# A change to a kernel

A Trainium2 kernel in raw Bass. Each change is traced through the code before it is run; then its result is given, and at the end why.

## The inputs

From the reference program:

~~~python
D_MODEL = 1024
BATCH = 1
SEQ = 256
DEPTH = 2
GRID_W = 64
CTX_LEN = 256
N_MIXERS = 2
Q_BLOCK = 128
NORM_EPS = 1e-6
ROPE_THETA = 10000.0
N_MOD = 6
MLA_HEADS = 8
MLA_Q_RANK = 384
MLA_KV_RANK = 256
MLA_NOPE_DIM = 128
MLA_ROPE_DIM = 64
MLA_V_DIM = 128
GQA_HEADS = 8
GQA_KV_HEADS = 2
GQA_GROUP = GQA_HEADS // GQA_KV_HEADS
GQA_HEAD_DIM = 128
PEER_HEADS = 8
PEER_N_KEYS = 128
PEER_N_EXPERTS = PEER_N_KEYS * PEER_N_KEYS
PEER_KEY_DIM = 256
PEER_HALF_DIM = PEER_KEY_DIM // 2
PEER_TOPK = 16
PEER_CHUNK = 128
kernel_name = 'hybrid_mla_gqa_peer_dit'
_drawn_inputs = setup_inputs
def setup_inputs(seed: int = 0) -> dict:
    key = jax.random.key(seed)
    ks = jax.random.split(key, 64)
    counter = [0]
    def nrm(shape, scale):
        k = ks[counter[0]]
        counter[0] += 1
        return jax.random.normal(k, shape, jnp.float32) * scale
    def gain(n):
        return 1.0 + nrm((n,), 0.02)
    d = D_MODEL
    inp = {
        'x': nrm((BATCH, SEQ, d), 1.0),
        'c': nrm((BATCH, d), 1.0),
        'ctx': nrm((BATCH, CTX_LEN, d), 1.0),
        'c_ctx': nrm((d,), 1.0),
    }
    for i in range(DEPTH):
        pre = 'l%d_' % i
        inp[pre + 'ada_w'] = nrm((d, N_MOD * d), 0.5 * d ** -0.5)
        inp[pre + 'ada_b'] = nrm((N_MOD * d,), 0.01)
        inp[pre + 'norm_mix'] = gain(d)
        inp[pre + 'norm_ffn'] = gain(d)
        if i % N_MIXERS == 0:
            inp[pre + 'mla_w_in'] = nrm((d, MLA_Q_RANK + MLA_KV_RANK + MLA_ROPE_DIM), d ** -0.5)
            inp[pre + 'mla_q_norm'] = gain(MLA_Q_RANK)
            inp[pre + 'mla_w_uq'] = nrm((MLA_Q_RANK, MLA_HEADS * (MLA_NOPE_DIM + MLA_ROPE_DIM)), MLA_Q_RANK ** -0.5)
            inp[pre + 'mla_kv_norm'] = gain(MLA_KV_RANK)
            inp[pre + 'mla_w_ukv'] = nrm((MLA_KV_RANK, MLA_HEADS * (MLA_NOPE_DIM + MLA_V_DIM)), MLA_KV_RANK ** -0.5)
            inp[pre + 'mla_w_o'] = nrm((MLA_HEADS * MLA_V_DIM, d), (MLA_HEADS * MLA_V_DIM) ** -0.5)
        else:
            inp[pre + 'gqa_w_qkv'] = nrm((d, (GQA_HEADS + 2 * GQA_KV_HEADS) * GQA_HEAD_DIM), d ** -0.5)
            inp[pre + 'gqa_q_norm'] = gain(GQA_HEAD_DIM)
            inp[pre + 'gqa_k_norm'] = gain(GQA_HEAD_DIM)
            inp[pre + 'gqa_w_o'] = nrm((GQA_HEADS * GQA_HEAD_DIM, d), (GQA_HEADS * GQA_HEAD_DIM) ** -0.5)
        inp[pre + 'peer_w_query'] = nrm((d, PEER_HEADS * PEER_KEY_DIM), d ** -0.5)
        inp[pre + 'peer_k1'] = nrm((PEER_HEADS, PEER_N_KEYS, PEER_HALF_DIM), PEER_HALF_DIM ** -0.5)
        inp[pre + 'peer_k2'] = nrm((PEER_HEADS, PEER_N_KEYS, PEER_HALF_DIM), PEER_HALF_DIM ** -0.5)
        inp[pre + 'peer_u'] = nrm((PEER_N_EXPERTS, d), d ** -0.5)
        inp[pre + 'peer_v'] = nrm((PEER_N_EXPERTS, d), 1.0)
    inp['norm_out'] = gain(d)
    return inp
def setup_inputs(seed=0):
    import zlib
    import numpy as np
    out = dict(_drawn_inputs(seed))
    spreads = {}
    factors = {'l0_norm_mix': 4.983,
     'l0_mla_q_norm': 7.521,
     'l0_mla_kv_norm': 4.278,
     'l1_ada_b': 2.704,
     'l1_norm_mix': 8.0,
     'l1_gqa_q_norm': 8.0,
     'l1_gqa_k_norm': 8.0,
     'norm_out': 7.697,
     'l1_norm_ffn': 6.757}
    for name, (base, spread) in spreads.items():
        noise = np.random.default_rng([zlib.crc32(name.encode()), seed]).standard_normal(out[name].shape)
        drawn = base * np.exp(spread * noise) if base else spread * noise
        out[name] = __import__('jax').numpy.asarray(drawn.astype(out[name].dtype))
    for name, factor in factors.items():
        out[name] = (out[name] * factor).astype(out[name].dtype)
    return out
~~~

## The kernel

This version passes the check below. Parts that the changes do not touch are left out, as marked.

~~~python
import math
from contextlib import ExitStack
import numpy as np
import concourse.bass as bass
from concourse import mybir
F32, BF16, U32, I32 = mybir.dt.float32, mybir.dt.bfloat16, mybir.dt.uint32, mybir.dt.int32
ALU = mybir.AluOpType
ACT = mybir.ActivationFunctionType
AX = mybir.AxisListType
P = 128
D = 1024
KD = D // P
CTX, SEQ = 256, 256
TOK = CTX + SEQ
NC = TOK // P
CC = CTX // P
EPS = 1e-6
H = 8
NOPE, ROPE = 128, 64
QR, KVR = 384, 256
# ... lines 21 to 65 left out
class Kernel:
# ... lines 67 to 69 left out
    def sem(self, name):
        self.names += 1
        handle = self.nc.alloc_semaphore(name=f"{name}_{self.names}")
        self.phase_sems.append(handle)
        return handle
# ... lines 75 to 84 left out
    def build(self):
        nc = self.nc
        with ExitStack() as ctx:
            self.ctx = ctx
            sb = lambda n, s, d=F32: ctx.enter_context(nc.sbuf_tensor(n, s, d))
# ... lines 90 to 92 left out
            turned = sb("hT", [P, KD * TOK])
# ... lines 94 to 105 left out
    def ada_load_rows(self, layer, i, rows, eng, loaded):
        bias = self.ada_columns(self.dram["ada_b"][layer:layer + 1, :], i)
        for s in range(NQ):
            eng.dma_start(rows[s * Q:s * Q + 2], bias[s].broadcast_to([2, 512])).then_inc(loaded, 16)
# ... lines 110 to 123 left out
    def places(self):
        v = self.view
        A, X, S = self.arena, self.aux, self.small
# ... lines 127 to 148 left out
        self.cs, self.cs_late = v(X, 3584, KD, Q), v(X, 4992, KD, Q)
        self.gcol = v(S, 0, 5)
        self.ident2 = S[:, 8:72]
        self.iota = S[:, 72:88]
        self.iota_i = v(S, 88, TOPK, dtype=I32)
        self.idx = v(S, 104, 4, TOPK, dtype=I32)
# ... lines 155 to 162 stand in the diff
        self.posi = v(S, 440, 2, TOPK, dtype=U32)
        self.sel = v(S, 472, 2, TOPK)
# ... lines 165 to 171 stand in the diff
        self.gkT, self.gV = v(A, 24576, GKV, TOK), v(A, 25600, NC, GKV * P)
        self.w_kv = v(A, 27648, KD, 512)
        self.probs_g, self.pT_g = v(A, 27648, 2, TOK), v(A, 28672, 2, TOK)
        self.qT_g = v(A, 29696, 2, H, P)
        self.w_q_half = [v(A, 2 * D * at, KD, 512) for at in (10, 7)]
        self.w_o_half = [v(A, 2 * D * at, H // 2, D) for at in (2, 4)]
        self.M1, self.M0 = S[:, 312:344], S[:, 576:640]
# ... lines 179 to 182 left out
        self.tables = v(hc, D, 4, 2 * P)
        self.o_g, self.o_late = v(hc, 0, 2, P), v(hc, 0, H, P)
# ... lines 185 to 191 stand in the diff
    def mod_line(self, layer, kd, seg):
        at = layer * MODW + seg * D
        return self.modd[kd:kd + 1, at:at + D]
# ... lines 195 to 221 left out
    def trunk(self):
        nc, d, v, sem = self.nc, self.dram, self.view, self.sem
        self.places()
        self.ring_places()
        x, h, hT_at, bank, ident = self.x, self.h, self.hT_at, self.bank, self.ident
# ... lines 227 to 232 left out
        rope_rows_ctx = v(self.aux, 3328, CC, 2 * ROPE)
# ... lines 234 to 236 left out
        probs_ctx, pT_ctx = v(self.aux, 3840, CC, CTX), v(self.aux, 4352, CC, CTX)
# ... lines 238 to 240 left out
        kn_lat = self.qk[:, 1024:1536]
        h_lat = h[:, CC * D:]
# ... lines 243 to 250 stand in the diff
        steps = LAYERS * ADA_ROUNDS * KD
        self.modd = nc.dram_tensor("mod_rows", (2, LAYERS * MODW), F32, kind="Internal").ap()
# ... lines 253 to 268 left out
        ident_loaded, x_ctx_loaded, c_loaded, silu_done, cs_zero, ada_used, gains_loaded, bank_taken, rows_done, stored = (
            sem(n) for n in ("ident_loaded", "x_ctx_loaded", "c_loaded", "silu_done", "cs_zero", "ada_used", "gains_loaded", "bank_taken", "rows_done", "stored"))
        ada_loaded = [sem(f"ada_loaded{i}") for i in range(8)]
        rows_loaded = [sem(f"bias_loaded{i}") for i in range(2)]
        ctx_rows_loaded = sem("ctx_rows_loaded")
        rstd0_done, m_done, m0_copied, x_lat_loaded, nt_moved = (sem(n) for n in ("rstd0_done", "m_done", "m0_copied", "x_lat_loaded", "nt_moved"))
        w_in_loaded = [sem(f"w_in_loaded{i}") for i in range(2)]
        small_loaded, w_uv_loaded, rope_lat_loaded = (sem(n) for n in ("small_loaded", "w_uv_loaded", "rope_lat_loaded"))
# ... lines 277 to 290 stand in the diff
        iota_done, token, idx_ready, top_ready, gate_done = (sem(n) for n in ("iota_done", "token", "idx_ready", "top_ready", "gate_done"))
        gathered = [sem(f"gathered{i}") for i in range(16)]
        slots_free, dots_done, gelu_done, gate_ready, gid_done, diag_ready, acc_free = (
            sem(n) for n in ("slots_free", "dots_done", "gelu_done", "gate_ready", "gid_done", "diag_ready", "acc_free"))
        chain, warmed, part_used, acc_copied, closed = sem("chain"), sem("warmed"), sem("part_used"), sem("acc_copied"), sem("closed")
        kv_loaded, gqa_loaded, rows1_loaded = (
# ... lines 297 to 306 stand in the diff
            return (2 + hd % 4) if lat else hd % 4
        def head_turn(hd, lat):
# ... lines 309 to 328 left out
        def a_count(c, half):
            return CC * half + c + 1 if c < CC else 2 * c + half + 1
# ... lines 331 to 354 left out
        def raw_of(i):
            what = RAW[i]
            keys = not isinstance(what, str)
            chunk = what if keys else 2 if what[0] == "q" else 3
            return keys, chunk, GKV if keys else 4
# ... lines 360 to 363 left out
        with nc.Block() as block:
            @block.sync
            def _(sp):
# ... lines 367 to 385 left out
                sp.dma_start(x[:, 0:CC], d["tokens"][:, 0:CC]).then_inc(x_ctx_loaded, 16)
# ... lines 387 to 438 left out
                sp.dma_start(self.rope_rows, d["rope_rows"][:, CC:]).then_inc(rope_lat_loaded, 16)
                for j in range(2, 7):
                    job(j)
                sp.wait_ge(v_done, 8)
# ... lines 443 to 466 left out
                for kd in range(2):
                    sp.dma_start(self.mod_rows1[16 * kd:16 * kd + 16, :], self.modd[kd, MODW:MODW + 2 * D].rearrange("(r n) -> r n", n=P)).then_inc(gqa_loaded, 16)
                sp.dma_start(self.gain_g, d["gain_g"].broadcast_to([P, 2 * P]).rearrange("p (a b) -> p a b", a=2)).then_inc(gqa_loaded, 16)
                sp.dma_start(self.rope_g, d["rope_g"][:, CC:]).then_inc(gqa_loaded, 16)
# ... lines 471 to 481 left out
                sp.wait_ge(z_ready, 2)
                for i, seg in enumerate((G_A, SC_F)):
                    sp.dma_start(self.ffn_rows1[i], self.mod_row(1, LAT, seg)).then_inc(rows1_loaded, 16)
                sp.wait_ge(raw_done, 2)
# ... lines 486 to 494 left out
                sp.wait_ge(raw_done, 7)
# ... lines 496 to 498 left out
                sp.wait_ge(ptr_done, 8)
# ... lines 500 to 503 left out
                sp.wait_ge(added, NC + CC)
# ... lines 505 to 508 left out
                for ready, (i, at, width) in enumerate(((0, 0, D), (1, 0, D // 2), (1, D // 2, D // 2))):
                    sp.wait_ge(out_ready, ready + 1)
                    sp.dma_start(self.out[0, i * P:(i + 1) * P, at:at + width], h[:, (CC + i) * D + at:(CC + i) * D + at + width]).then_inc(out_stored, 16)
                sp.wait_ge(out_stored, 48)
# ... lines 513 to 519 stand in the diff
                def store_rows(r):
                    pool.wait_ge(rows_done, r + 1)
# ... lines 522 to 544 left out
                for n in range(SLOTS):
# ... lines 546 to 562 left out
                    if pos == 11 and prior is not None and n >= 64 and prior < 64:
                        pool.wait_ge(hf_ready, NC)
                    elif prior is not None and n >= FIRST * TOPK and prior < FIRST * TOPK and pos in (10, 11, 7, 8):
                        pool.wait_ge(raw_done, 9)
# ... lines 567 to 572 left out
                    elif pos == IN_ROWS:
                        pool.wait_ge(nt_done, 2 * NC)
                    elif pos == 11:
                        pool.wait_ge(hf_ready, CC)
                    elif pos >= 12:
                        pool.wait_ge(hf_ready, NC + CC)
                    elif pos < 4:
                        pool.wait_ge(y_done, 3 + pos)
# ... lines 581 to 584 left out
                    elif pos < 10:
                        pool.wait_ge(a_done, 2 * NC)
                    else:
                        pool.wait_ge(hf_ready, NC)
# ... lines 589 to 593 left out
            def _(pe):
                def ada(n):
# ... lines 596 to 598 left out
                    self.ada_products(bank[0], n % KD, ada_slot(n), self.cs if n < 40 else self.cs_late).then_inc(ada_used, 1)
# ... lines 600 to 631 left out
                def k_proj(hd, lat, b):
                    wk_head = head_views(hd, lat)[1]
                    width = TOK if lat else CTX
# ... lines 635 to 1136 left out
                pe.wait_ge(hf_ready, 2)
                transposes(1, h, (bank[6], bank[7]), ft_done)
                pe.wait_ge(ft_copied, 4)
# ... lines 1140 to 1182 left out
                        fill.run(2 * (n * NG + g) + 1)
            @block.scalar
# ... lines 1185 to 1191 stand in the diff
                def row_copies(c, banks, done, copied, count):
                    for q in range(2):
                        act.wait_ge(done, count + q + 1)
                        nc.scalar.copy(hT_at(slice(4 * q, 4 * q + 4), c * P, P), banks[q][:].rearrange("p (a b) -> p a b", a=4)).then_inc(copied, 1)
                def an_squares(c, banks, junk):
                    act.wait_ge(a_done, a_count(c, 0))
                    if c:
                        act.wait_ge(asq_done, 2 * c)
                    nc.scalar.activation(junk[:, 0:QR], banks[0][:, 0:QR], ACT.Square, accum_out=assq[:, c, 0:1]).then_inc(asq_done, 1)
# ... lines 1201 to 1208 stand in the diff
                    nc.scalar.mul(an[:, QR:QR + KVR], banks[1][:, 0:KVR], arstd[:, c, 1:2]).then_inc(an_scaled, 1)
                def first_rows(kd, stage):
                    cs = slice(CC * kd, CC * kd + CC)
                    if stage == 0:
                        act.wait_ge((x_ctx_loaded, x_lat_loaded)[kd], 16)
# ... lines 1214 to 1221 stand in the diff
                            nc.scalar.mul(h[:, c * D:(c + 1) * D], x[:, c, :], rstd[:, c:c + 1]).then_inc(h_ready, 1)
                def first_copies(c, banks, ks):
                    for k in ks:
                        act.wait_ge(nt_done, 2 * c + k // 4 + 1)
                        nc.scalar.activation(hT_at(k, c * P, P), banks[k // 4][:, k % 4 * P:k % 4 * P + P], ACT.Identity,
                                             bias=first_column(c, 0, k), scale=first_column(c, 1, k)).then_inc(nt_copied, 1)
# ... lines 1228 to 1237 left out
                for c in range(CC):
                    act.wait_ge(v_done, 2 * c + 1)
                    nc.scalar.copy(V[:, c, 0:512], (bank[7], bank[3])[c][:]).then_inc(v_copied, 1)
                    act.wait_ge(v_done, 2 * c + 2)
                    nc.scalar.copy(V[:, c, 512:], (bank[2], bank[4])[c][:]).then_inc(v_copied, 1)
# ... lines 1243 to 1250 left out
                def ctx_exps(u):
# ... lines 1252 to 1254 left out
                    for c in range(CC):
                        nc.scalar.activation(probs_ctx[:, c, :], bank[3][:, c * 256:c * 256 + 256], ACT.Exp,
                                             bias=nbias[:, 2 * u + c:2 * u + c + 1], scale=scale, accum_out=rsum[:, 2 * u + c:2 * u + c + 1]).then_inc(exp_done, 1)
                def ctx_copy_pt(u):
# ... lines 1259 to 1261 left out
                    nc.scalar.copy(pT_ctx, bank[5][:].rearrange("p (a b) -> p a b", a=CC)).then_inc(pt_copied, 1)
# ... lines 1263 to 1270 left out
                nc.scalar.copy(self.cs_late, self.cs).then_inc(silu_done, 1)
                first_rows(1, 0)
                def ffn_norm(c, i=None):
# ... lines 1274 to 1281 stand in the diff
                        act.wait_ge(sc_done, 20)
                    elif c:
# ... lines 1284 to 1305 left out
                def warm_gelu():
# ... lines 1307 to 1309 left out
                    nc.scalar.activation(self.warm, self.iota[:, 0:1], ACT.Gelu).then_inc(warmed, 1)
                def warm_sqrt():
# ... lines 1312 to 1314 left out
                    nc.scalar.activation(self.warm, self.iota[:, 0:1], ACT.Sqrt).then_inc(warmed, 1)
                def warm_exp():
                    act.wait_ge(warmed, warms[0])
                    warms[0] += 1
                    nc.scalar.activation(self.warm, self.iota[:, 0:1], ACT.Exp).then_inc(warmed, 1)
                def gates(m, warm=True):
                    act.wait_ge(top_ready, m + 1)
                    nc.scalar.activation(self.gate[:, m % 4, :], self.top, ACT.Exp, bias=self.nb, accum_out=self.es).then_inc(gate_done, 1)
# ... lines 1323 to 1366 left out
                def lat():
# ... lines 1368 to 1499 left out
                    yield 330
# ... lines 1501 to 1508 stand in the diff
                def z_copies(c, ks):
                    for k in ks:
                        act.wait_ge(zt_done, 2 * c + k // 4 + 1)
                        nc.scalar.activation(hT_at(k, MIX_TO[c], P), bank[6 + k // 4][:, k % 4 * P:k % 4 * P + P], ACT.Identity,
                                             bias=layer_column(c, 0, k), scale=layer_column(c, 1, k)).then_inc(zt_copied, 1)
                def raw_squares(i):
                    keys, c, heads = raw_of(i)
                    act.wait_ge(raw_done, RAW_COUNT[i])
                    if i:
                        act.wait_ge(turned, i)
                    for j in range(heads):
                        last = nc.scalar.activation(raw_temps(i)[1][:, j, :], raw_heads(i)[:, j, :], ACT.Square, accum_out=self.psq[:, i, j:j + 1])
                    last.then_inc(psq_done, 1)
                    if keys and i < 4:
                        nc.scalar.copy(self.gV[:, c, :], bank[RAW_BANK[i]][:, GKV * P:2 * GKV * P]).then_inc(gv_copied, 1)
                def last_values():
                    act.wait_ge(raw_done, 6)
# ... lines 1526 to 1533 stand in the diff
                    src = bank[TURN_BANK[i]][:, 0:heads * P].rearrange("p (a b) -> p a b", b=P)
                    dst = self.gkT[:, :, c * P:(c + 1) * P] if keys else self.qT_g[:, c - CC, 4 * int(RAW[i][1]):4 * int(RAW[i][1]) + 4, :]
                    nc.scalar.copy(dst, src).then_inc(ptr_copied, 1)
                def g_exps(u):
# ... lines 1538 to 1541 left out
                    nc.scalar.activation(self.probs_g[:, u % 2, :], b[:], ACT.Exp, bias=nbias[:, u:u + 1], scale=GQK,
# ... lines 1543 to 1564 left out
                        if u in between:
                            between[u]()
# ... lines 1567 to 1574 stand in the diff
                    act.wait_ge(evac_done, NC)
                    squares(3, zsq_done)
# ... lines 1577 to 1612 left out
                def copy_accumulators(c):
                    if c == 1:
                        act.wait_ge(hf_ready, NC)
# ... lines 1616 to 1669 left out
            def _(dve):
# ... lines 1671 to 1675 left out
                def ada_rows(r):
# ... lines 1677 to 1689 left out
                    first = ((SC_A, None, SC_F)[i] * D - i * ADA) // 512 * Q
                    part = at[first:first + 2 * Q]
                    gain = gains[(2 * Q if i == 0 else 0):(4 * Q if i == 0 else 2 * Q)]
                    nc.vector.scalar_tensor_tensor(out=part, in0=part, scalar=1.0, in1=gain, op0=ALU.add, op1=ALU.mult).then_inc(rows_done, 1)
                def norm_rows(c, scale_row, shift_row, ready):
# ... lines 1695 to 1731 stand in the diff
                ada_rows(0)
                dve.wait_ge(m_done, 1)
# ... lines 1734 to 1736 left out
                for c, b in ((0, bank[6]), (1, bank[4])):
                    for k in range(4, KD):
                        dve.wait_ge(nt_done, 2 * c + 2)
                        nc.vector.tensor_scalar(hT_at(k, c * P, P), b[:, k % 4 * P:k % 4 * P + P],
# ... lines 1741 to 1747 stand in the diff
                for c in range(CC):
                    for j in range(6):
                        dve.wait_ge(at_done, 2 * c + j // 3 + 1)
                        src, dst = bank[5 + j // 3][:, (j % 3) * P:(j % 3 + 1) * P], cT[:, j, c * P:(c + 1) * P]
                        if j < 5:
                            nc.vector.tensor_scalar(dst, src, self.gcol[:, j:j + 1], None, ALU.mult).then_inc(at_copied, 1)
                        else:
                            nc.vector.tensor_copy(dst, src).then_inc(at_copied, 1)
                def rotate(dst, b, hd):
                    dve.wait_ge(qn_copied, hd + 1)
                    nc.vector.tensor_tensor(dst, b[:, 256:512], self.rope_cols, ALU.mult).then_inc(qr_copied, 1)
                def ctx_maxima(u):
# ... lines 1760 to 1762 left out
                    nc.vector.tensor_scalar(nbias[:, at], nmax[:, at], scale, None, ALU.mult).then_inc(mx_done, 1)
                def normalise(hd, probs, width):
# ... lines 1765 to 1767 left out
                    nc.vector.tensor_tensor(probs, probs, rinv[:, i:i + 2].unsqueeze(2).broadcast_to([P, 2, width]), ALU.mult).then_inc(p_ready, 1)
# ... lines 1769 to 1787 left out
                def add_half(c, n, b, gate_row, done, value):
                    dve.wait_ge(done, value)
                    xs = x[:, c, 512 * n:512 * n + 512]
                    link(nc.vector.tensor_tensor(b[:], b[:], gate_row[:, 512 * n:512 * n + 512], ALU.mult))
                    link(nc.vector.tensor_tensor(xs, xs, b[:], ALU.add))
                def add_mix(c, banks, gate_row, done, waits):
                    for n in range(2):
                        add_half(c, n, banks[n], gate_row, done, waits[n])
# ... lines 1796 to 1803 stand in the diff
                    link(nc.vector.max(out_v[:, 0:8], src))
                    link(nc.vector.max_index(out_i[:, 0:8], out_v[:, 0:8], src))
# ... lines 1806 to 1866 left out
                def dots(n, g, ks):
                    for o in ks:
# ... lines 1869 to 1872 left out
                        last = nc.vector.tensor_tensor_reduce(
                            out=slot_at(at)[:, 0:D], in0=slot_at(at)[:, 0:D], in1=h[:, c * D:(c + 1) * D], scale=1.0, scalar=0.0,
                            op0=ALU.mult, op1=ALU.add, accum_out=self.a[:, n % 2, k:k + 1])
                        if o == GRP - 1 or o == GRP - 2 and closes(n, g):
                            last.then_inc(dots_done, 1)
                dve.wait_ge(ctx_rows_loaded, 48)
# ... lines 1879 to 1885 stand in the diff
                dve.sem_inc(tops_done, 1)
                dve.wait_ge(stored, 16 * NQ * (LAYERS * ADA_ROUNDS - 1))
# ... lines 1888 to 1892 left out
                add_mix(1, (bank[6], bank[7]), self.mix_rows[:, 0], y_done, (6, 6))
                ffn_rstd(1)
                norm_rows(1, self.mix_rows[:, 1], self.gate_f, hf_ready)
                def add_output(e, stage, other):
                    c = ORDER[e]
                    for m in range(2):
# ... lines 1899 to 1901 left out
                        link(nc.vector.tensor_tensor(part[0:64], bank[m][64:P, :], even[0:64], ALU.add))
                        link(nc.vector.tensor_tensor(part[64:P], bank[2 + m][0:64, :], even[64:P], ALU.add))
                    dve.sem_inc(acc_free, 1)
                    if e % 2 == 0:
                        dve.wait_ge(rows_spread, (1, 5, 7)[e // 2])
# ... lines 1907 to 1915 stand in the diff
                def z_copies(c, ks):
                    for k in ks:
# ... lines 1918 to 1927 stand in the diff
                    link(nc.vector.reciprocal(self.prstd[:, i, 0:heads], self.pstd[:, i, 0:heads]))
                    if keys and i < 4:
                        dve.wait_ge(gv_copied, c + 1)
                    link(nc.vector.tensor_tensor(raw_temps(i)[0], raw_heads(i), self.prstd[:, i, 0:heads].unsqueeze(2).broadcast_to([P, heads, P]), ALU.mult))
                def raw_turn(i):
                    keys, c, heads = raw_of(i)
                    n1, n2, n3 = raw_temps(i)
                    if i:
                        dve.wait_ge(ptr_done, i)
                    if c < CC:
                        nc.vector.tensor_tensor(n3, n1, self.gain_g[:, 1, :].unsqueeze(1).broadcast_to([P, heads, P]), ALU.mult).then_inc(turned, 1)
# ... lines 1939 to 1945 left out
                    nc.vector.tensor_tensor(n3, n3, n2, ALU.add).then_inc(turned, 1)
# ... lines 1947 to 1954 left out
                def g_maxima(u):
# ... lines 1956 to 1958 left out
                    nc.vector.tensor_scalar(nbias[:, u:u + 1], nmax[:, u:u + 1], GQK, None, ALU.mult).then_inc(mx_done, 1)
                def g_normalise(u):
                    dve.wait_ge(exp_done, 4 * H + u + 1)
                    link(nc.vector.reciprocal(rinv[:, u:u + 1], rsum[:, u:u + 1]))
                    nc.vector.tensor_scalar(self.probs_g[:, u % 2, :], self.probs_g[:, u % 2, :], rinv[:, u:u + 1], None, ALU.mult).then_inc(p_ready, 1)
                def g_attention(first, between, behind={}):
                    for u in range(H):
# ... lines 1966 to 1968 left out
                        g_normalise(first + u)
# ... lines 1970 to 1980 stand in the diff
                        dve.wait_ge(rows_spread, 6)
                    for at, width in ((0, D),) if i == NC else ((0, D // 2), (D // 2, D // 2)):
                        nc.vector.scalar_tensor_tensor(out=h[:, c * D + at:c * D + at + width], in0=x[:, c, at:at + width], scalar=rstd[:, c:c + 1],
# ... lines 1984 to 1997 stand in the diff
                    ffn_rstd(2, NC)
                    norm_rows(2, self.ffn_rows1[1], self.ffn_rows1[2], hf_ready)
# ... lines 2000 to 2005 left out
                    def next_tops():
                        dve.wait_ge(sc_done, 19)
# ... lines 2008 to 2014 stand in the diff
                    def rest_chosen():
                        choose(FIRST + 1, 2)
# ... lines 2017 to 2025 left out
                    dve.sem_inc(added, 1)
                    ffn_rstd(3, NC + 1)
                    norm_rows(3, self.ffn_rows1[1], self.ffn_rows1[2], hf_ready)
                def lat():
                    for c, at in ((2, 8), (3, 14)):
# ... lines 2031 to 2037 stand in the diff
                        yield at + 1
                        an_rstd(c)
                    def maxima(hd):
# ... lines 2041 to 2044 left out
                        nc.vector.tensor_scalar(nbias[:, 2 * hd:2 * hd + 2], nmax[:, 2 * hd:2 * hd + 2], scale, None, ALU.mult).then_inc(mx_done, 1)
# ... lines 2046 to 2077 left out
                    norm_rows(2, self.ffn_rows[:, 1], self.ffn_rows[:, 2], hf_ready)
                    add_mix(3, (bank[6], bank[7]), self.ffn_rows[:, 0], part_used, (5, 8))
                    yield 97
# ... lines 2081 to 2095 stand in the diff
                        if i == 1:
                            yield 180
                            dve.wait_ge(zt_done, 4)
# ... lines 2099 to 2187 left out
def kernel(**inputs):
# ... lines 2189 to 2193 left out
    def by_head(w):
        rows, heads, n = w.shape
# ... lines 2196 to 2232 left out
    dram = {k: nc.dram_tensor(f"in_{k}", a.shape, mybir.dt.from_np(a.dtype), kind="ExternalInput").ap() for k, a in arrays.items()}
# ... lines 2234 to 2238 left out
~~~

## The check

Each version is built for the chip and then run in the instruction-level simulator with its race detector on. The run must end, and the outputs must be finite and agree with the reference within bounds. A version can fail by a data race, a semaphore race, a deadlock, NaN or inf, wrong values, a read of memory that it has not written, or a refusal by the build. The simulator fills memory that was never written with NaN and refuses most reads of bytes that still belong to an earlier tile.

## Change 1, to the kernel above

~~~diff
--- before.py
+++ after.py
@@ -155,8 +155,8 @@
         self.gate = v(S, 168, 4, TOPK)
         self.a = v(S, 232, 2, TOPK)
         self.w = v(S, 264, 2, TOPK)
-        self.stat = [v(S, 296 + 4 * i, NC) for i in range(4)]
-        self.an_stat = [v(S, 312 + 8 * i, NC, 2) for i in range(4)]
+        self.stat = [v(S, 296 + 4 * i, NC) for i in range(3)]
+        self.an_stat = [v(S, 312 + 8 * i, NC, 2) for i in range(3)]
         self.soft = [S[:, 344 + 16 * i:360 + 16 * i] for i in range(4)]
         self.top = S[:, 408:424]
         self.pos = v(S, 424, TOPK, dtype=U32)
@@ -165,7 +165,7 @@
         self.indf = v(S, 504, 2, TOPK)
         self.nb, self.es, self.er = S[:, 536:537], S[:, 538:539], S[:, 540:541]
         self.c_cols = v(S, 544, KD, 2)
-        self.warm = S[:, 560:561]
+        self.warm, self.eps = S[:, 560:561], S[:, 561:562]
         self.gid = v(X, 7040, GRP, 64)
         self.OH8 = v(X, 7040, 2 * 8, TOPK).rearrange("p (a b) n -> p a b n", a=2)
         qk, hc = self.qk, self.h
@@ -185,7 +185,7 @@
         self.wq_third, self.keys_third = [v(A, 29696, KD, P), v(qk, 0, KD, P)], v(qk, 1024, 2, NKEY)
         self.ffn_rows1 = [self.x[:, 0, :], self.x[:, 1, :], A[:, 26624:27648]]
         self.out_gain = self.x[:, 0, :]
-        self.psq, self.pvar, self.pstd, self.prstd = (v(S, 576 + 32 * i, 8, 4) for i in range(4))
+        self.psq, self.pstd, self.prstd = (v(S, 576 + 32 * i, 8, 4) for i in range(3))
     def mod_row(self, layer, kd, seg):
         at = layer * MODW + seg * D
         return self.modd[kd:kd + 1, at:at + D].broadcast_to([P, D])
@@ -243,8 +243,8 @@
         def slot_at(at):
             return h_lat if at == IN_ROWS else in_arena[:, at, :]
         probs_lat, pT_lat = v(h_lat, 0, 2, TOK), v(h_lat, 1024, NC, 256)
-        ssq, var, std, rstd = self.stat
-        assq, avar, astd, arstd = self.an_stat
+        ssq, std, rstd = self.stat
+        assq, astd, arstd = self.an_stat
         nmax, nbias, rsum, rinv = self.soft
         Q_BANK, S_BANK = bank[4], bank[5]
         scale = 1.0 / math.sqrt(NOPE + ROPE)
@@ -277,14 +277,14 @@
         w_o_loaded = [sem(f"w_o_loaded{i}") for i in range(2)]
         head_loaded = [sem(f"head_loaded{i}") for i in range(6)]
         part_loaded = [sem(f"part_loaded{i}") for i in range(4)]
-        sq_done, mean_done, sqrt_done, h_ready, nt_done, nt_copied = (
-            sem(n) for n in ("sq_done", "mean_done", "sqrt_done", "h_ready", "nt_done", "nt_copied"))
-        a_done, asq_done, amean_done, asqrt_done, rstd_done, an_scaled, kr_done, an_read, at_done, at_copied, v_done, v_copied = (
-            sem(n) for n in ("a_done", "asq_done", "amean_done", "asqrt_done", "rstd_done", "an_scaled", "kr_done", "an_read", "at_done", "at_copied", "v_done", "v_copied"))
+        sq_done, sqrt_done, h_ready, nt_done, nt_copied = (
+            sem(n) for n in ("sq_done", "sqrt_done", "h_ready", "nt_done", "nt_copied"))
+        a_done, asq_done, asqrt_done, rstd_done, an_scaled, kr_done, an_read, at_done, at_copied, v_done, v_copied = (
+            sem(n) for n in ("a_done", "asq_done", "asqrt_done", "rstd_done", "an_scaled", "kr_done", "an_read", "at_done", "at_copied", "v_done", "v_copied"))
         qp_done, kp_done, qn_copied, qr_copied, kn_copied, s_done, mx_done, exp_done, p_ready, pt_done, pt_copied, pv_done, o_copied = (
             sem(n) for n in ("qp_done", "kp_done", "qn_copied", "qr_copied", "kn_copied", "s_done", "mx_done", "softmax_exp_done", "p_ready", "pt_done", "pt_copied", "pv_done", "o_copied"))
-        y_done, added, fsq_done, fmean_done, fsqrt_done, hf_ready, ft_done, ft_copied = (
-            sem(n) for n in ("y_done", "added", "fsq_done", "fmean_done", "fsqrt_done", "hf_ready", "ft_done", "ft_copied"))
+        y_done, added, fsq_done, fsqrt_done, hf_ready, ft_done, ft_copied = (
+            sem(n) for n in ("y_done", "added", "fsq_done", "fsqrt_done", "hf_ready", "ft_done", "ft_copied"))
         wq_loaded, next_loaded, evac_done = [sem(f"wq_loaded{i}") for i in range(2)], sem("next_loaded"), sem("evac_done")
         keys_loaded, q_done, q_copied, sc_done, tops_done, later_copied, later_done = (
             sem(n) for n in ("keys_loaded", "q_done", "q_copied", "sc_done", "tops_done", "later_copied", "later_done"))
@@ -297,10 +297,10 @@
             sem(n) for n in ("kv_loaded", "gqa_loaded", "rows1_loaded"))
         w_q_loaded, w_o1_loaded = [sem(f"w_q_loaded{i}") for i in range(2)], [sem(f"w_o1_loaded{i}") for i in range(2)]
         m1_copied, line_landed, rows_spread = sem("m1_copied"), sem("line_landed"), sem("rows_spread")
-        zsq_done, zmean_done, zsqrt_done, zrstd_done, z_ready, zt_done, zt_copied = (
-            sem(n) for n in ("zsq_done", "zmean_done", "zsqrt_done", "zrstd_done", "z_ready", "zt_done", "zt_copied"))
-        raw_done, psq_done, pmean_done, psqrt_done, raw_read, turned, ptr_done, ptr_copied, gv_copied = (
-            sem(n) for n in ("raw_done", "psq_done", "pmean_done", "psqrt_done", "raw_read", "turned", "ptr_done", "ptr_copied", "gv_copied"))
+        zsq_done, zsqrt_done, zrstd_done, z_ready, zt_done, zt_copied = (
+            sem(n) for n in ("zsq_done", "zsqrt_done", "zrstd_done", "z_ready", "zt_done", "zt_copied"))
+        raw_done, psq_done, psqrt_done, raw_read, turned, ptr_done, ptr_copied, gv_copied = (
+            sem(n) for n in ("raw_done", "psq_done", "psqrt_done", "raw_read", "turned", "ptr_done", "ptr_copied", "gv_copied"))
         gy_done = sem("gy_done")
         out_ready, out_stored = sem("out_ready"), sem("out_stored")
         def head_buffer(hd, lat):
@@ -513,7 +513,7 @@
             @block.gpsimd
             def _(pool):
                 nc.gpsimd.iota(self.iota_i, pattern=[[1, TOPK]], base=0, channel_multiplier=0).then_inc(iota_done, 1)
-                pool.wait_ge(cs_zero, 4)
+                pool.wait_ge(cs_zero, 5)
                 self.ada_load_rows(0, 0, rows[0], pool, rows_loaded[0])
                 self.ada_load_gains(0, range(NQ), gains, pool, gains_loaded)
                 self.ada_load_rows(0, 1, rows[1], pool, rows_loaded[1])
@@ -1185,7 +1185,7 @@
             def _(act):
                 act.dma_start(self.c_cols, d["c_cols"]).then_inc(c_loaded, 16)
                 act.wait_ge(c_loaded, 16)
-                act.wait_ge(cs_zero, 1)
+                act.wait_ge(cs_zero, 2)
                 nc.scalar.activation(self.cs[:, :, 0:2], self.c_cols, ACT.Silu).then_inc(silu_done, 1)
                 def squares(c, done):
                     nc.scalar.activation(h[:, c * D:(c + 1) * D], x[:, c, :], ACT.Square, accum_out=ssq[:, c:c + 1]).then_inc(done, 1)
@@ -1201,8 +1201,9 @@
                     act.wait_ge(a_done, a_count(c, 1))
                     nc.scalar.activation(junk[:, QR:QR + KVR], banks[1][:, 0:KVR], ACT.Square, accum_out=assq[:, c, 1:2]).then_inc(asq_done, 1)
                 def an_sqrt(c):
-                    act.wait_ge(amean_done, 2 * c + 2)
-                    nc.scalar.activation(astd[:, c, :], avar[:, c, :], ACT.Sqrt).then_inc(asqrt_done, 1)
+                    act.wait_ge(asq_done, 2 * c + 2)
+                    for j, width in enumerate((QR, KVR)):
+                        nc.scalar.activation(astd[:, c, j:j + 1], assq[:, c, j:j + 1], ACT.Sqrt, bias=self.eps, scale=1.0 / width).then_inc(asqrt_done, 1)
                 def an_scale(c, an, banks):
                     act.wait_ge(rstd_done, c + 1)
                     nc.scalar.mul(an[:, 0:QR], banks[0][:, 0:QR], arstd[:, c, 0:1]).then_inc(an_scaled, 1)
@@ -1214,8 +1215,8 @@
                         for c in range(CC * kd, CC * kd + CC):
                             squares(c, sq_done)
                     if stage == 1:
-                        act.wait_ge(mean_done, kd + 1)
-                        nc.scalar.activation(std[:, cs], var[:, cs], ACT.Sqrt).then_inc(sqrt_done, 1)
+                        act.wait_ge(sq_done, CC * kd + CC)
+                        nc.scalar.activation(std[:, cs], ssq[:, cs], ACT.Sqrt, bias=self.eps, scale=1.0 / D).then_inc(sqrt_done, 1)
                     if stage == 2:
                         act.wait_ge(rstd0_done, kd + 1)
                         for c in range(CC * kd, CC * kd + CC):
@@ -1274,8 +1275,8 @@
                     i = c if i is None else i
                     act.wait_ge(added, i + 1)
                     squares(c, fsq_done)
-                    act.wait_ge(fmean_done, i + 1)
-                    nc.scalar.activation(std[:, c:c + 1], var[:, c:c + 1], ACT.Sqrt).then_inc(fsqrt_done, 1)
+                    act.wait_ge(fsq_done, i + 1)
+                    nc.scalar.activation(std[:, c:c + 1], ssq[:, c:c + 1], ACT.Sqrt, bias=self.eps, scale=1.0 / D).then_inc(fsqrt_done, 1)
                 def first_queries(e, c, layer=0):
                     act.wait_ge(q_done, 32 * layer + 2 * c + e + 1 + 2 * (c and layer))
                     if c and layer:
@@ -1501,8 +1502,8 @@
                     out_norm(4, 2)
                     warm_gelu()
                 def z_sqrt(c):
-                    act.wait_ge(zmean_done, c + 1)
-                    nc.scalar.activation(std[:, c:c + 1], var[:, c:c + 1], ACT.Sqrt).then_inc(zsqrt_done, 1)
+                    act.wait_ge(zsq_done, c + 1)
+                    nc.scalar.activation(std[:, c:c + 1], ssq[:, c:c + 1], ACT.Sqrt, bias=self.eps, scale=1.0 / D).then_inc(zsqrt_done, 1)
                 def z_rows(c):
                     act.wait_ge(zrstd_done, c + 1)
                     nc.scalar.mul(h[:, c * D:(c + 1) * D], x[:, c, :], rstd[:, c:c + 1]).then_inc(z_ready, 1)
@@ -1526,8 +1527,8 @@
                     nc.scalar.copy(self.gV[:, 3, :], bank[1][:, GKV * P:2 * GKV * P]).then_inc(gv_copied, 1)
                 def raw_sqrt(i):
                     heads = raw_of(i)[2]
-                    act.wait_ge(pmean_done, i + 1)
-                    nc.scalar.activation(self.pstd[:, i, 0:heads], self.pvar[:, i, 0:heads], ACT.Sqrt).then_inc(psqrt_done, 1)
+                    act.wait_ge(psq_done, i + 1)
+                    nc.scalar.activation(self.pstd[:, i, 0:heads], self.psq[:, i, 0:heads], ACT.Sqrt, bias=self.eps, scale=1.0 / P).then_inc(psqrt_done, 1)
                 def turned_copies(i):
                     keys, c, heads = raw_of(i)
                     act.wait_ge(ptr_done, i + 1)
@@ -1567,8 +1568,8 @@
                 def out_norm(i, c):
                     act.wait_ge(evac_done, i + 1)
                     squares(c, zsq_done)
-                    act.wait_ge(zmean_done, i + 1)
-                    nc.scalar.activation(std[:, c:c + 1], var[:, c:c + 1], ACT.Sqrt).then_inc(zsqrt_done, 1)
+                    act.wait_ge(zsq_done, i + 1)
+                    nc.scalar.activation(std[:, c:c + 1], ssq[:, c:c + 1], ACT.Sqrt, bias=self.eps, scale=1.0 / D).then_inc(zsqrt_done, 1)
                 def second_layer():
                     copy_accumulators(NC - 1)
                     warm_sqrt()
@@ -1695,37 +1696,29 @@
                     hc = h[:, c * D:(c + 1) * D]
                     link(nc.vector.scalar_tensor_tensor(out=hc, in0=x[:, c, :], scalar=rstd[:, c:c + 1], in1=scale_row, op0=ALU.mult, op1=ALU.mult))
                     nc.vector.tensor_tensor(hc, hc, shift_row, ALU.add).then_inc(ready, 1)
-                def an_mean(c):
+                def an_rope(c, an, b, rope, kr):
                     dve.wait_ge(asq_done, 2 * c + 2)
-                    for j, width in enumerate((QR, KVR)):
-                        nc.vector.tensor_scalar(avar[:, c, j:j + 1], assq[:, c, j:j + 1], 1.0 / width, EPS, ALU.mult, ALU.add).then_inc(amean_done, 1)
-                def an_rope(c, an, b, rope, kr):
-                    dve.wait_ge(a_done, a_count(c, 1))
                     dst = an[:, QR + KVR:QR + KVR + ROPE]
                     link(nc.vector.tensor_tensor(kr[:, 0, :], b[:, KVR:KVR + ROPE], rope[:, 0:ROPE], ALU.mult))
                     link(nc.vector.tensor_tensor(kr[:, 1, :], b[:, KVR + ROPE:KVR + 2 * ROPE], rope[:, ROPE:2 * ROPE], ALU.mult))
                     link(nc.vector.tensor_tensor(dst, kr[:, 0, :], kr[:, 1, :], ALU.add))
                     link(nc.vector.tensor_copy(an[:, QR + KVR + ROPE:2 * HALF], dst))
                 def an_rstd(c):
-                    dve.wait_ge(asqrt_done, c + 1)
+                    dve.wait_ge(asqrt_done, 2 * c + 2)
                     nc.vector.reciprocal(arstd[:, c, :], astd[:, c, :]).then_inc(rstd_done, 1)
                 def an_finish(c):
                     dve.wait_ge(an_scaled, 2 * c + 2)
                     dve.sem_inc(an_read, 1)
+                nc.vector.memset(self.eps, EPS).then_inc(cs_zero, 1)
                 nc.vector.memset(self.cs, 0.0).then_inc(cs_zero, 1)
                 for tile in (rows[0], gains, rows[1]):
                     nc.vector.memset(tile, 0.0).then_inc(cs_zero, 1)
                 dve.wait_ge(iota_done, 1)
                 link(nc.vector.tensor_copy(self.iota, self.iota_i))
-                def first_mean(kd):
-                    cs = slice(CC * kd, CC * kd + CC)
-                    dve.wait_ge(sq_done, CC * kd + CC)
-                    nc.vector.tensor_scalar(var[:, cs], ssq[:, cs], 1.0 / D, EPS, ALU.mult, ALU.add).then_inc(mean_done, 1)
                 def first_rstd(kd):
                     cs = slice(CC * kd, CC * kd + CC)
                     dve.wait_ge(sqrt_done, kd + 1)
                     nc.vector.reciprocal(rstd[:, cs], std[:, cs]).then_inc(rstd0_done, 1)
-                first_mean(0)
                 first_rstd(0)
                 dve.wait_ge(ident_loaded, 16)
                 link(nc.vector.tensor_tensor(self.ident2, ident[:, 0:64], ident[:, 64:P], ALU.add))
@@ -1741,7 +1734,6 @@
                                                 first_column(c, 1, k), first_column(c, 0, k), ALU.mult, ALU.add).then_inc(nt_moved, 1)
                 dve.wait_ge(small_loaded, 48)
                 for c in range(CC):
-                    an_mean(c)
                     an_rope(c, an_ctx[:, c], bank[2 + 2 * c], rope_rows_ctx[:, c], kr_ctx)
                     an_rstd(c)
                     an_finish(c)
@@ -1796,8 +1788,6 @@
                     dve.sem_inc(added, 1)
                 def ffn_rstd(c, i=None):
                     i = c if i is None else i
-                    dve.wait_ge(fsq_done, i + 1)
-                    nc.vector.tensor_scalar(var[:, c:c + 1], ssq[:, c:c + 1], 1.0 / D, EPS, ALU.mult, ALU.add).then_inc(fmean_done, 1)
                     dve.wait_ge(fsqrt_done, i + 1)
                     link(nc.vector.reciprocal(rstd[:, c:c + 1], std[:, c:c + 1]))
                 def top16(out_v, out_i, src, work):
@@ -1879,7 +1869,6 @@
                 add_mix(0, (bank[4], bank[7]), self.mix_rows[:, 0], y_done, (1, 2))
                 ffn_rstd(0)
                 norm_rows(0, self.mix_rows[:, 1], self.gate_f, hf_ready)
-                first_mean(1)
                 dve.wait_ge(sc_done, 1)
                 for side in range(2):
                     tops_now(0, side, 0)
@@ -1907,9 +1896,6 @@
                     link(nc.vector.tensor_tensor(stage, stage, self.gate_f, ALU.mult))
                     link(nc.vector.tensor_tensor(x[:, c, :], x[:, c, :], stage, ALU.add))
                     dve.sem_inc(evac_done, 1)
-                def z_mean(i, c):
-                    dve.wait_ge(zsq_done, i + 1)
-                    nc.vector.tensor_scalar(var[:, c:c + 1], ssq[:, c:c + 1], 1.0 / D, EPS, ALU.mult, ALU.add).then_inc(zmean_done, 1)
                 def z_rstd(i, c):
                     dve.wait_ge(zsqrt_done, i + 1)
                     nc.vector.reciprocal(rstd[:, c:c + 1], std[:, c:c + 1]).then_inc(zrstd_done, 1)
@@ -1918,10 +1904,6 @@
                         dve.wait_ge(zt_done, 2 * c + k // 4 + 1)
                         nc.vector.tensor_scalar(hT_at(k, MIX_TO[c], P), bank[6 + k // 4][:, k % 4 * P:k % 4 * P + P],
                                                 layer_column(c, 1, k), layer_column(c, 0, k), ALU.mult, ALU.add).then_inc(zt_copied, 1)
-                def raw_mean(i):
-                    heads = raw_of(i)[2]
-                    dve.wait_ge(psq_done, i + 1)
-                    nc.vector.tensor_scalar(self.pvar[:, i, 0:heads], self.psq[:, i, 0:heads], 1.0 / P, EPS, ALU.mult, ALU.add).then_inc(pmean_done, 1)
                 def raw_scale(i):
                     keys, c, heads = raw_of(i)
                     dve.wait_ge(psqrt_done, i + 1)
@@ -1970,11 +1952,9 @@
                         if u in behind:
                             behind[u]()
                 def raw_all(i):
-                    raw_mean(i)
                     raw_scale(i)
                     raw_turn(i)
                 def out_rows(i, c):
-                    z_mean(i, c)
                     z_rstd(i, c)
                     dve.wait_ge(zrstd_done, i + 1)
                     if i == NC:
@@ -1984,14 +1964,11 @@
                                                        in1=self.out_gain[:, at:at + width], op0=ALU.mult, op1=ALU.mult).then_inc(out_ready, 1)
                 def second_layer():
                     add_output(NC - 1, *evac_stage(NC - 1))
-                    z_mean(3, 3)
                     z_rstd(3, 3)
-                    raw_mean(3)
                     z_copies(3, range(4, KD))
                     raw_scale(3)
                     raw_turn(3)
                     raw_all(4)
-                    raw_mean(5)
                     g_attention(0, {1: lambda: raw_scale(5), 2: lambda: raw_turn(5)})
                     dve.wait_ge(rows1_loaded, 48)
                     add_mix(2, (bank[4], bank[5]), self.ffn_rows1[0], gy_done, (H, H))
@@ -2008,7 +1985,6 @@
                         for side in range(2):
                             tops(FIRST + 1, side, S_BANK[:, (2 * side + 1) * NKEY:(2 * side + 2) * NKEY])
                         dve.sem_inc(tops_done, 1)
-                    raw_mean(7)
                     def half_turned():
                         raw_turn(7)
                         finish_gates(FIRST)
@@ -2031,7 +2007,6 @@
                         yield at
                         if c == 2:
                             dve.wait_ge(rope_lat_loaded, 32)
-                        an_mean(c)
                         if c == 3:
                             dve.wait_ge(at_done, 6)
                         an_rope(c, an_lat, bank[7], self.rope_rows[:, c - CC], kr_lat)
@@ -2081,15 +2056,11 @@
                     ffn_rstd(3)
                     norm_rows(3, self.ffn_rows[:, 1], self.ffn_rows[:, 2], hf_ready)
                     for i, b in enumerate((132, 152, 196)):
-                        yield b + 2
-                        z_mean(i, i)
                         yield b + 4
                         z_rstd(i, i)
-                        yield b + 12
+                        yield b + 14
                         if i == 0:
                             dve.wait_ge(gqa_loaded, 64)
-                        raw_mean(i)
-                        yield b + 14
                         raw_scale(i)
                         yield b + 15
                         raw_turn(i)
~~~

### Trace

1. Hunks in order.
 - Small arena S: `self.stat` and `self.an_stat` go from four tiles to three, and `self.eps` is new at S[:, 561:562].
 - `psq, pstd, prstd` now start at 576, 608 and 640, and `pvar` is gone. The unpacking drops `var` and `avar`.
 - Semaphores `mean_done`, `amean_done`, `fmean_done`, `zmean_done` and `pmean_done` are gone.
 - `cs_zero` waits become 5 (pool) and 2 (act).
 - ACT: `an_sqrt`, `first_rows` stage 1, `ffn_norm`, `z_sqrt`, `raw_sqrt` and `out_norm` read the sums directly, with `bias=self.eps` and a scale. Each waits on ACT's own square semaphore.
 - DVE: `an_mean`, `first_mean`, `z_mean`, `raw_mean` and the mean in `ffn_rstd` are removed. `an_rope` waits `asq_done`, `an_rstd` waits 2c+2, and a memset of eps is added.
 - Generator: yields b+2 and b+12 are removed.

2. Layout of S. `stat` takes 296-299, 300-303 and 304-307. `an_stat` takes 312-319, 320-327 and 328-335, inside the old 312-343. `c_cols` is 8*2 words from 544, so 544-559. `warm` is 560 and eps is 561. The next printed tile starts at 576. `psq` is 576-607, `pstd` 608-639 and `prstd` 640-671, within the old span that ended at 703. No printed tile covers 561; lines 127-148 and 179-182 are left out.

3. Do `pstd` and M0 collide? M0 is S[:, 576:640], so `pstd` takes the half that `pvar` had. The writer is now ACT, not DVE. `raw_sqrt(0)` comes after `raw_squares(0)`, which waits `raw_done`. The raw products use layer-1 hT, whereas `first_copies` and DVE's `nt_moved` copies belong to layer 0's start. The M0 readers are upstream of the new write. M1 at 312-343 is loaded for layer 1, after the last `arstd` use in `an_scale(3)`; the new tiles are a subset of the old columns.

4. Who writes eps before its first read? `nc.vector.memset(self.eps, EPS).then_inc(cs_zero, 1)` is first, then cs. DVE is strict FIFO, so `cs_zero` reads 1 after eps, 2 after cs, 3 after rows[0], 4 after gains and 5 after rows[1]. ACT executes `act.wait_ge(cs_zero, 2)` before Silu, and every Sqrt follows it on ACT's queue. Both eps and cs are covered. Pool needs all three row tiles zeroed before its DMAs, and 5 includes `rows[1]`; 4 would not have. All increments come from one engine in order, so no other increment can meet a wait early. Any `cs_zero` wait in left-out lines cannot be judged.

5. Operand legality and value. The bias is a [P,1] fp32 SBUF tile and the scale is an immediate. The Trainium skill's ScalarE page gives `func(scale * in + bias)`, so Sqrt(ssq/1024 + 1e-6) equals the old tensor_scalar followed by Sqrt. The widths are 1/QR, 1/KVR, 1/D and 1/P, matching the old ones per column. For `an_sqrt`, j=0 takes column 0 (QR) and j=1 takes column 1 (KVR), the columns `an_squares` fills.

6. Same-engine read after write on ACT: is the accumulator output complete when Sqrt reads it?
 - `first_rows`, kd=0: squares for c=0,1 give `sq_done` 2, and the wait is 2. For kd=1 the wait is 4.
 - `ffn_norm`: i=0 waits 1; i=NC waits 5, i=5 waits 6. Each follows its own increment.
 - `an_sqrt`: c=0 waits 2, c=3 waits 8, with two squares per chunk.
 - `z_sqrt(c)` waits c+1, and `out_norm(4, 2)` waits 5.
 - `raw_sqrt(i)` waits i+1. `raw_squares` increments on its last head only, but ACT is FIFO, so earlier heads are complete.
 Each read has a completion wait.

7. Could ACT now wait on a square it issues later? The old DVE mean waited on that same count before raising the mean semaphore, and ACT's old wait needed the mean. A square issued after its Sqrt would already have closed a cycle. Removing the DVE leg removes edges only, so no new cycle forms.

8. `asqrt_done`: each chunk now increments twice. `dve.wait_ge(asqrt_done, 2 * c + 2)` gives 2, 4, 6 and 8, so both columns of `astd` are complete before the reciprocal. A wait of c+1 would be short, but the printed one is full.

9. `an_rope` lost `dve.wait_ge(a_done, a_count(c, 1))`. Its replacement `asq_done >= 2c+2` is reached only after ACT waited `a_done` at `a_count(c, 1)` (3 for c=0, 4 for c=1, 6 for c=2, 8 for c=3) and finished the square. PE's write of the bank is therefore ordered before DVE's read. Bank sharing: ACT reads `banks[1]` in its square, and DVE reads `b` only after that square is complete. ACT's next read is `an_scale`, behind `rstd_done`, which DVE raises after the rope. No PSUM overlap appears. At c=3 the `at_done` 6 wait still precedes the write of `an`.

10. Did a removed DVE wait protect anything else? `squares` writes junk in h[c], which `norm_rows` overwrites. DVE now waits `fsqrt_done` i+1, raised by a Sqrt that itself followed `fsq_done` i+1, so the order is transitive. In `raw_scale`, `psqrt_done` i+1 likewise implies `psq_done` i+1, covering the PSUM heads and the n2 scratch. `out_rows` gets the same through `zsqrt_done`.

11. Overwrites of `std[c]`: its last DVE reader must precede ACT's next Sqrt, since the mean no longer relays DVE order. `first_rstd` on chunk c precedes DVE's `added` for that chunk, which `ffn_norm` awaits. `ffn_rstd` reads precede `evac_done`, awaited before `squares(3, zsq_done)` and in `out_norm`; the other z squares' waits are left out, but their x input is also produced by DVE's evacuation. `z_rstd` on 2 and 3 precedes `added` for layer 1. `ssq` is now read and written by ACT only, with `sqrt_done`, `fsqrt_done` or `zsqrt_done` returning through DVE between uses.

12. Removed early stalls on DVE include `raw_mean(3)` before `z_copies(3, ...)`, and `raw_mean(5)` before `g_attention`. Each following PSUM read has its own wait (`zt_done` 7 or 8, or those of `g_maxima`, partly left out), and `raw_scale` waits for itself. PE's reuse of raw banks is governed by waits in left-out lines; no `psq_done` order through the mean is visible there. The `gqa_loaded` 64 wait moved to b+14 still precedes `raw_scale(0)` and `raw_turn(0)`. Yield keys remain increasing: 136, 146, 147, 156, 166, 167, 180.

13. Weighing: no printed fault was found. The riskiest new access is ACT's first Sqrt reading `self.eps`, closed by `act.wait_ge(cs_zero, 2)`. Next is `std` written without the DVE relay, closed by `added` and `evac_done`. The remaining risk lies in left-out waits on `cs_zero` or `asqrt_done`. The forecast is a pass.

Verdict before the run: it passes the check (chance of passing: 88 in 100).

### Result

The version passed the check. It also gave the right result on a Trainium2 chip.

## Why change 1 passed

A near version failed with a data race:

~~~text
PsumBankConflict: PSUM bank conflict (core 0): Activation READ(bank2) and the earlier DVE READ(bank2) both use PSUM bank 2, partitions 0-31, and nothing orders them: the earlier instruction is DVE instruction #20 and engine Activation is only synchronized with DVE instructions through #19.
Prior Instruction I-14589 : DVE TensorTensor wait:S[a_done_49]>=3 out=[dt.float32@aux_set+2048:[[7296, 128], [1, 64]]] in=[dt.float32@bank2_set+256:[[512, 128], [1, 64]], dt.float32@aux_set+3328:[[7296, 128], [1, 64]]] op=AluOpType.mult  update:S[chain_119]++1
[cut]
~~~

From that version to this one:

~~~diff
--- before.py
+++ after.py
@@ -1698,5 +1698,5 @@
                     nc.vector.tensor_tensor(hc, hc, shift_row, ALU.add).then_inc(ready, 1)
                 def an_rope(c, an, b, rope, kr):
-                    dve.wait_ge(a_done, a_count(c, 1))
+                    dve.wait_ge(asq_done, 2 * c + 2)
                     dst = an[:, QR + KVR:QR + KVR + ROPE]
                     link(nc.vector.tensor_tensor(kr[:, 0, :], b[:, KVR:KVR + ROPE], rope[:, 0:ROPE], ALU.mult))
~~~

The fragile place is `an_rope`. It reads `bank[2 + 2 * c]` on DVE, and `an_squares` reads the same bank on ACT for its second square. PE's `a_done` releases both readers: for c=0, `a_count(0, 1)` is 2 + 0 + 1 = 3. Before the change, `an_mean(c)` ran ahead of `an_rope` and waited `asq_done` at 2c+2, so DVE came after ACT's square. Deleting `an_mean` removes that order. The new `dve.wait_ge(asq_done, 2 * c + 2)` in `an_rope` restores it. The count of 2 is reached only when both squares of chunk 0 are complete, and the second of them had itself waited `a_done` at 3, so PE's write is ordered too.

The near version kept only the `a_done` wait. Its message shows DVE's TensorTensor with `wait:S[a_done_49]>=3` reading bank2, and an Activation read of bank2 that nothing orders against it. The message cuts off before it names the Activation; it is likely the second square.

The rule is in the message and in the Trainium skill's PSUM page: two engines on one bank and quadrant collide, reads against reads included. ACT's next read of the bank, in `an_scale`, waits `rstd_done`, which DVE raises after the rope.

The trace in hindsight. Step 9 decided it: it follows the replaced wait and orders both bank reads, with counts 3, 4, 6 and 8 that recount correctly. Step 13 still ranks the `self.eps` read as riskiest, although the near version failed at step 9's place.

Step 7 holds for the DVE leg that it speaks of. The `cs_zero` waits, which rise from 4 to 5 and from 1 to 2, lie outside that leg, and step 4 shows that they are met. Step 12 is false in "`zt_done` 7 or 8": k runs from 4 to 7 with c=3, so every wait is 2*3 + 1 + 1 = 8.

Steps 3, 11 and 12 lean on left-out lines for the M0 and M1 lifetimes, the other z squares and PE's reuse of the raw banks. The pass settles these for the checker's run.

To carry over. When a small instruction is removed from one engine, check whether its wait also kept a later PSUM read on that engine behind another engine's read of the same bank, since a wait on the producer alone does not order two readers.
